# A change to a kernel

A Trainium2 kernel in Tile. Each change is traced through the code before it is run; then its result is given, and at the end why.

## The inputs

From the reference program:

~~~python
D_MODEL = 1024
BATCH = 1
SEQ = 1024
DEPTH = 1
DEC_BATCH = 8
DEC_SEQ = 8
PAST_LEN = 4096
PAGE_SIZE = 128
CONV_CH = D_MODEL
CONV_WIDTH = 31
N_SLOTS = 8
HEAD_DIM = 64
GROUPS = ((128, 1), (512, 4), (2048, 16))
N_GROUPS = len(GROUPS)
ATT_W = N_SLOTS * HEAD_DIM
QKV_W = N_GROUPS * ATT_W
Q_BLK = 128
ALPHA = (2.0 * DEPTH) ** 0.25
BETA = (8.0 * DEPTH) ** -0.25
LN_EPS = 1e-5
SPLITS = (CONV_CH, CONV_CH, CONV_CH, QKV_W, QKV_W, QKV_W, ATT_W, D_MODEL, D_MODEL)
IN_W = sum(SPLITS)
kernel_name = "gated_conformer_dilated_alibi_deepnorm_step"
_first_inputs = setup_inputs
_narrow_inputs = setup_inputs
~~~

The reference program's inputs, by name, type and shape:

~~~text
x_prompt: float32 [1, 1024, 1024]
x_sample: float32 [8, 8, 1024]
cache_kv_w128: float32 [8, 128, 2, 8, 64]
cache_kv_w512: float32 [8, 512, 2, 8, 64]
cache_kv_w2048: float32 [8, 2048, 2, 8, 64]
state_conv: float32 [8, 30, 1024]
w_in: float32 [1024, 10240]
b_in: float32 [10240]
conv_w: float32 [31, 1024]
conv_b: float32 [1024]
conv_ln_g: float32 [1024]
conv_ln_b: float32 [1024]
w_a: float32 [1024, 1024]
w_b: float32 [512, 1024]
w_out: float32 [1024, 1024]
ln_g: float32 [1024]
ln_b: float32 [1024]
~~~

## The kernel

This version passes the check below.

~~~python
from contextlib import ExitStack
import numpy as np
import concourse.bass as bass
from concourse import mybir
from concourse._compat import with_exitstack
F32 = mybir.dt.float32
F32R = mybir.dt.float32r
AF = mybir.ActivationFunctionType
ALU = mybir.AluOpType
AX = mybir.AxisListType
PSUM = bass.MemoryType.PSUM
DRAM = bass.MemoryType.DRAM
P = 128
D = 1024
KT = D // P
NP_ = 1024
NS = 64
NT = NP_ + NS
CHUNKS = ((0, 384), (384, 352), (736, 352))
GROUPS = ((128, 1), (512, 4), (2048, 16))
ALPHA = 2.0 ** 0.25
EPS = 1e-5
NEG = -1e30
F_AVAL, F_AGATE, F_ZA, F_Q, F_K, F_V, F_ZB, F_GA, F_GB = 0, 8, 16, 24, 36, 48, 60, 64, 72
TCKW = {"schedule_with_timeline_sim": True}
HP = 1500
LP = -800
BURSTS = (((0, 1), (2, 3), (4, 5), (6, 7)), ((0, 1, 2, 3), (4, 5), (6, 7)), ((0, 1, 2, 3), (4, 5, 6, 7)))
SYNC = mybir.DependencyInfo(mybir.DependencyClass.Sync, mybir.DependencyReason.DATA)
V_SLOTS = (14, 15, 16, 17, 19, 21, 22, 23)
B_CONV = (2, 4, 6, 8, 11)
W_CONV = ((5,), (6,), (7,), ())
@with_exitstack
def trunk_kernel(ctx, tc, I, O):
    nc = tc.nc
    sync, act, dve, pool, pe = nc.sync, nc.scalar, nc.vector, nc.gpsimd, nc.tensor
    const = ctx.enter_context(tc.tile_pool(name="const", bufs=1))
    xs = ctx.enter_context(tc.tile_pool(name="xs", bufs=1))
    wp = ctx.enter_context(tc.tile_pool(name="wp", bufs=2))
    sp = ctx.enter_context(tc.tile_pool(name="sp", bufs=1))
    hp = ctx.enter_context(tc.tile_pool(name="hp", bufs=1))
    tiny = ctx.enter_context(tc.tile_pool(name="tiny", bufs=2))
    psm = ctx.enter_context(tc.tile_pool(name="psm", bufs=1, space=PSUM))
    dram = ctx.enter_context(tc.tile_pool(name="dram", bufs=1, space=DRAM))
    uid = [0]
    def nm(s):
        uid[0] += 1
        return f"{s}_{uid[0]}"
    def slot(i, shape, dt=F32, n="s"):
        return sp.tile(shape, dt, tag=f"S{i}", name=nm(n))
    def xslot(i, shape, dt=F32R, n="x"):
        return xs.tile(shape, dt, tag=f"X{i}", name=nm(n))
    def half(tag, shape, bufs, dt=F32):
        return hp.tile(shape, dt, tag=tag, bufs=bufs, name=nm(tag))
    def mm_ps():
        return psm.tile([P, 512], F32, tag="mm", bufs=3, name=nm("mm"))
    def s_ps():
        return psm.tile([P, 2, 512], F32, tag="S", bufs=1, name=nm("S"))
    def pt_ps():
        return psm.tile([P, 512], F32, tag="PT", bufs=2, name=nm("PT"))
    def o_ps():
        return psm.tile([P, 512], F32, tag="O", bufs=1, name=nm("O"))
    raw_first = wp.tile([P, D], F32, tag="raw", name=nm("raw"))
    xraw = [slot(8 + k, [P, NT], n="xraw") for k in range(KT)]
    for q in range(4):
        w = slice(q * 256, (q + 1) * 256)
        sync.dma_start(out=raw_first[:, w], in_=I["w_in"][F_Q][:, w])
        for k in (2 * q, 2 * q + 1):
            sync.dma_start(out=xraw[k][:, :CHUNKS[0][1]], in_=I["xT"][:, k, :CHUNKS[0][1]])
    raw_second = wp.tile([P, D], F32, tag="raw", name=nm("raw"))
    sync.dma_start(out=raw_second, in_=I["w_in"][F_K])
    for c0, cn in CHUNKS[1:]:
        for k in range(KT):
            sync.dma_start(out=xraw[k][:, c0:c0 + cn], in_=I["xT"][:, k, c0:c0 + cn])
    xhi = [xslot(k, [P, NT]) for k in range(KT)]
    xlo = [xslot(8 + k, [P, NT]) for k in range(KT)]
    def split(dst_hi, dst_lo, src):
        h = act.activation(out=dst_hi, in_=src, func=AF.Copy)
        dve.tensor_tensor(out=dst_lo, in0=src, in1=dst_hi.bitcast(F32), op=ALU.subtract)
        return h
    def cload(name, shape):
        t = const.tile(shape, F32, name=nm(name))
        sync.dma_start(out=t, in_=I[name])
        return t
    def load_w(src, n, raw=None, parts=1):
        if raw is None:
            raw = wp.tile([P, D], F32, tag="raw", name=nm("raw"))
            sync.dma_start(out=raw[:, :n], in_=src)
        hi = wp.tile([P, D], F32R, tag="hi", name=nm("hi"))
        lo = wp.tile([P, D], F32R, tag="lo", name=nm("lo"))
        with tc.high_priority(HP):
            for i in range(0, n, n // parts):
                s = split(hi[:, i:i + n // parts], lo[:, i:i + n // parts], raw[:, i:i + n // parts])
            pace(s)
        return hi, lo
    copies = []
    for g, step in ((2, 255), (1, 252), (0, 120)):
        W = GROUPS[g][0]
        for b in range(8):
            for r in range(0, W - 8, step):
                copies.append((O[f"nb{g}"][b, r:r + step], I[f"cache{g}"][b, r + 8:r + 8 + step]))
    credit = [0.0, 0.0]
    def pace(ins):
        credit[0] += credit[1]
        while credit[0] >= 1.0 and copies:
            credit[0] -= 1.0
            dst, src = copies.pop(0)
            with tc.issue_after(ins.ins):
                act.dma_start(out=dst, in_=src)
    w0 = load_w(None, D, raw_first, parts=4)
    for ci, (c0, cn) in enumerate(CHUNKS):
        if ci == 1:
            w1 = load_w(None, D, raw_second)
        for k in range(KT):
            split(xhi[k][:, c0:c0 + cn], xlo[k][:, c0:c0 + cn], xraw[k][:, c0:c0 + cn])
    b_sb = cload("b_in", [P, 80])
    ident = cload("ident", [P, P])
    sel = cload("sel", [P, 32])
    hmask = cload("hmask", [P, 8])
    convw = cload("conv_w", [P, 8, 31])
    convb = cload("conv_b", [P, 8])
    clg = cload("conv_ln_g", [P, 8])
    clb = cload("conv_ln_b", [P, 8])
    ones = const.tile([P, P], F32, name="ones")
    pool.memset(ones, 1.0 / D)
    eps = const.tile([P, 1], F32, name="eps")
    pool.memset(eps, EPS)
    bq8 = const.tile([P, 12], F32, name="bq8")
    dve.tensor_scalar(out=bq8, in0=b_sb[:, F_Q:F_Q + 12], scalar1=0.125, scalar2=None, op0=ALU.mult)
    def proj_chunk(parts, c0, cn):
        ps = mm_ps()
        ops = []
        for hi, lo, xh, xl in parts:
            for k in range(len(xh)):
                w = slice(k * P, (k + 1) * P)
                x = slice(c0, c0 + cn)
                ops += [(hi[:, w], xh[k][:, x]), (hi[:, w], xl[k][:, x]), (lo[:, w], xh[k][:, x])]
        for i, (a, b) in enumerate(ops):
            pe.matmul(ps[:, :cn], a, b, start=(i == 0), stop=(i == len(ops) - 1))
        return ps[:, :cn]
    def proj(parts, evac):
        for ci, (c0, cn) in enumerate(CHUNKS):
            evac(ci, c0, cn, proj_chunk(parts, c0, cn))
    def in_proj(f, evac, w=None):
        hi, lo = w or load_w(I["w_in"][f], D)
        proj([(hi, lo, xhi, xlo)], evac)
    def to_tile(dst, f, d, q=False):
        bias = bq8[:, f - F_Q:f - F_Q + 1] if q else b_sb[:, f:f + 1]
        def ev(ci, c0, cn, ps):
            n = min(cn, NP_ - c0)
            parts = [(dst[:, :NP_].rearrange("p (r i) -> p r i", r=d)[:, :, c0 // d:(c0 + n) // d],
                      ps[:, :n].rearrange("p (i r) -> p r i", r=d))]
            if d == 1:
                parts = [(dst[:, c0:c0 + cn], ps)]
            elif n < cn:
                parts.append((dst[:, NP_:], ps[:, n:]))
            for o, i in parts:
                act.activation(out=o, in_=i, func=AF.Identity, bias=bias, scale=0.125 if q else 1.0)
        return ev
    attn = [None] * 4
    keep = [slot(18, [P, NT], n="keep"), None, slot(20, [P, NT], n="keep")]
    qs = keep[0][:, :12 * NS].rearrange("p (g n) -> p g n", g=12)
    vn = [keep[2][:96, 512 * w:512 * w + 512] for w in range(2)]
    usv = []
    qkv_i = [0]
    rot = {}
    def rotate(key, slots):
        i = rot.get(key, 0)
        rot[key] = i + 1
        return slots[i % len(slots)]
    def qtiles(g):
        out = []
        for t in range(8):
            if g == 0:
                q = slice(t * P, (t + 1) * P)
                k = slice(max(t - 1, 0) * P, (t + 1) * P)
                out.append((q, k, 2 if t else 1, [t - 1, t] if t else [t]))
            elif g == 1:
                n, r = divmod(t, 4)
                q = slice(256 * r + P * n, 256 * r + P * (n + 1))
                k = slice(256 * r, 256 * r + P * (n + 1))
                out.append((q, k, 1 + n, [r, 4 + r] if n else [r]))
            else:
                q = slice(t * P, (t + 1) * P)
                out.append((q, q, 1, [t]))
        return out
    vd = dram.tile([3, NP_, 512], F32, name="vd")
    XP = None
    def project_v(g):
        nonlocal XP
        if XP is None:
            XP = slot(10, [P, KT, 2, NS], F32R, n="xp")
            for k in range(KT):
                pool.tensor_copy(out=XP[:, k, 0], in_=xhi[k][:, NP_:])
                pool.tensor_copy(out=XP[:, k, 1], in_=xlo[k][:, NP_:])
        wh, wl = [], []
        for i in range(4):
            raw = wp.tile([P, D], F32, tag="raw", name=nm("raw"))
            sync.dma_start(out=raw, in_=I["w_v"][g, :, i * D:(i + 1) * D])
            hi = slot(V_SLOTS[2 * i], [P, 2, 512], F32R, n="vhi")
            lo = slot(V_SLOTS[2 * i + 1], [P, 2, 512], F32R, n="vlo")
            with tc.high_priority(HP):
                s = split(hi.rearrange("p a b -> p (a b)"), lo.rearrange("p a b -> p (a b)"), raw)
                pace(s)
            wh += [hi[:, j] for j in range(2)]
            wl += [lo[:, j] for j in range(2)]
        vb = slot(11, [P, 512], n="vb")
        sync.dma_start(out=vb, in_=I["b_v"][g:g + 1].to_broadcast([P, 512]))
        n0 = NP_ - min(GROUPS[g][0], NP_)
        for t in range(9):
            ps = mm_ps()
            st = slot(rotate("vst", (12, 13)), [P, 512], n="vst")
            if t < 8:
                c = slice(t * P, (t + 1) * P)
                ops = []
                for k in range(KT):
                    ops += [(xhi[k][:, c], wh[k]), (xhi[k][:, c], wl[k]), (xlo[k][:, c], wh[k])]
                for i, (a, b) in enumerate(ops):
                    pe.matmul(ps, a, b, start=(i == 0), stop=(i == len(ops) - 1))
                dve.tensor_tensor(out=st, in0=ps, in1=vb, op=ALU.add)
                pool.dma_start(out=vd[g, c], in_=st)
                if t * P >= n0:
                    pool.dma_start(out=O[f"vt{g}"][t * P - n0:(t + 1) * P - n0], in_=st)
            else:
                ops = [(XP[:, k].rearrange("p a n -> p (a n)"), w[k]) for k in range(KT) for w in (wh, wl)]
                for i, (a, b) in enumerate(ops):
                    pe.matmul(ps, a, b, start=(i == 0), stop=(i == len(ops) - 1))
                act.activation(out=st[:NS], in_=ps[NS:], func=AF.Copy)
                dve.tensor_tensor(out=st[:NS], in0=ps[:NS], in1=st[:NS], op=ALU.add)
                dve.tensor_tensor(out=st[:NS], in0=st[:NS], in1=vb[:NS], op=ALU.add)
                for w in range(2):
                    pool.tensor_copy(out=vn[w][32 * g:32 * g + 32], in_=st[32 * w:32 * w + 32])
                pool.dma_start(out=O[f"vt{g}"][NP_ - n0:], in_=st[:NS])
    def load_v(f, g):
        vt = slot(rotate("vt", (6, 7)), [P, 8, P], n="vt")
        src = vd[g, :, f * P:(f + 1) * P]
        if g == 0:
            sync.dma_start(out=vt, in_=src.rearrange("(t p) x -> p t x", p=P))
        elif g == 1:
            for n in range(2):
                sync.dma_start(out=vt[:, 4 * n:4 * n + 4],
                               in_=src[512 * n:512 * n + 512].rearrange("(i r) x -> i r x", r=4))
        else:
            d = src.rearrange("(i t b) x -> b i t x", t=8, b=2)
            for b in range(2):
                sync.dma_start(out=vt[64 * b:64 * b + 64], in_=d[b])
        return vt
    pipe = []
    def visit(burst=None):
        with tc.high_priority(700):
            gate = pipe[-1]["exp"] if pipe else None
            if pipe and "pts" not in pipe[-1]:
                transposes(pipe[-1])
            if len(pipe) == 2 or burst is None:
                values(pipe.pop(0), gate)
            if burst:
                scores(burst, gate)
                pipe.append(burst)
    def together(m, gate):
        tc.add_manual_dep(m.ins, gate.ins.name, SYNC, reason="the row starts complete")
    def scores(x, gate):
        un = x["unit"]
        g, q, k, st, tiles = un["g"], un["q"], un["k"], un["st"], un["tiles"]
        off, n = {}, 0
        for t in x["tiles"]:
            off[t] = n
            n += tiles[t][2] * P
        ps = s_ps()
        for t in x["tiles"]:
            qc, kc, nb, _ = tiles[t]
            for h in range(2):
                hs = slice(64 * h, 64 * h + 64)
                m = pe.matmul(ps[:, h, off[t]:off[t] + nb * P], q[hs, qc], k[hs, kc], start=True, stop=True)
                if gate is not None:
                    together(m, gate)
                    gate = None
        pr = half("P", [P, 2, 512], 2)
        for t in x["tiles"]:
            nk = tiles[t][2] * P
            b0 = 0 if g == 2 else 256 - nk
            c = slice(off[t], off[t] + nk)
            for h in range(2):
                dve.tensor_tensor_reduce(out=pr[:, h, c], in0=ps[:, h, c], in1=un["bias"][:, h, b0:b0 + nk],
                                         scale=-1.0, scalar=3e38, op0=ALU.add, op1=ALU.min,
                                         accum_out=st[:, t, h, 0:1])
        blocks = []
        for t in x["tiles"]:
            c = slice(off[t], off[t] + tiles[t][2] * P)
            for h in range(2):
                x["exp"] = act.activation(out=pr[:, h, c], in_=pr[:, h, c], func=AF.Exp, scale=-1.0,
                                          bias=st[:, t, h, 0:1], accum_out=st[:, t, h, 1:2])
                blocks += [(t, h, j, off[t] + j * P) for j in range(tiles[t][2])]
        x["pr"], x["blocks"] = pr, blocks
    def transposes(x):
        blocks = x["blocks"]
        pts = half("PT", [P, 8, P], 2)
        for i0 in range(0, len(blocks), 4):
            part = blocks[i0:i0 + 4]
            pp = pt_ps()
            for i, (t, h, j, c) in enumerate(part):
                m = pe.transpose(pp[:, i * P:(i + 1) * P], x["pr"][:, h, c:c + P], ident)
                if i0 + i == 0:
                    together(m, x["exp"])
            src = pp[:, :len(part) * P]
            dst = pts[:, i0:i0 + len(part)].rearrange("p a b -> p (a b)")
            if i0:
                x["evac"] = act.activation(out=dst, in_=src, func=AF.Copy)
            else:
                dve.tensor_copy(out=dst, in_=src)
        x["pts"] = pts
    def values(x, gate):
        un = x["unit"]
        g, og, vt = un["g"], un["og"], un["vt"]
        place = {b[:3]: i for i, b in enumerate(x["blocks"])}
        first = True
        for t in x["tiles"]:
            _, _, nb, vb = un["tiles"][t]
            if t % 4 == 0:
                un["po"] = o_ps()
            po = un["po"]
            oc = slice((t % 4) * P, (t % 4 + 1) * P)
            for j in range(nb):
                for h in range(2):
                    m = pe.matmul(po[64 * h:64 * h + 64, oc], vt[:, vb[j], 64 * h:64 * h + 64],
                                  x["pts"][:, place[t, h, j]], start=(j == 0), stop=(j == nb - 1))
                    if first:
                        together(m, x["evac"])
                        if gate is not None and gate is not x["exp"]:
                            together(m, gate)
                        first = False
            if t % 4 == 3:
                t4 = t // 4
                if g == 0:
                    dst, src = og[:, 512 * t4:512 * (t4 + 1)], po
                elif g == 1:
                    dst = og[:, 512 * t4:512 * (t4 + 1)].rearrange("p (i r) -> p r i", r=4)
                    src = po.rearrange("p (r i) -> p r i", r=4)
                else:
                    dst = og.rearrange("p (i c) -> p c i", c=16)[:, 8 * t4:8 * t4 + 8]
                    src = po.rearrange("p (c i) -> p c i", c=8)
                if t4:
                    act.activation(out=dst, in_=src, func=AF.Copy)
                else:
                    dve.tensor_copy(out=dst, in_=src)
        if t == 7 and g:
            s2 = un["st"].rearrange("p t h x -> p t (h x)")
            scr = un["scr"]
            if g == 1:
                d = scr.rearrange("(n i r) x -> i n (r x)", n=2, r=4)
                pool.dma_start(out=d, in_=s2.rearrange("p (n r) x -> p n (r x)", n=2))
            else:
                d = scr.rearrange("(i t b) x -> b i t x", t=8, b=2)
                for b in range(2):
                    pool.dma_start(out=d[b], in_=s2[64 * b:64 * b + 64])
    def prompt_attention(f, g, q, k, vt, scr):
        bias = half("bias", [P, 2, 256], 1)
        sync.dma_start(out=bias, in_=I["pbias"][g, f])
        st = tiny.tile([P, 8, 2, 2], F32, tag="st", bufs=4, name=nm("st"))
        og = slot(rotate("O", (8, 9, 10, 11)), [P, NP_], n="og")
        un = {"g": g, "q": q, "k": k, "vt": vt, "scr": scr, "bias": bias, "st": st, "og": og, "tiles": qtiles(g)}
        for b in BURSTS[g]:
            visit({"unit": un, "tiles": b})
        return og, st if g == 0 else scr
    def combine(f, res):
        stn = tiny.tile([P, 3, 8, 4], F32, tag="stn", bufs=1, name=nm("stn"))
        dve.tensor_copy(out=stn[:, 0].rearrange("p t x -> p (t x)"), in_=res[0][1].rearrange("p t h x -> p (t h x)"))
        for g in (1, 2):
            pool.dma_start(out=stn[:, g], in_=res[g][1].rearrange("(t p) x -> p t x", p=P))
        nmax = stn.rearrange("p g t (h x) -> p g t h x", x=2)[:, :, :, :, 0]
        lsum = stn.rearrange("p g t (h x) -> p g t h x", x=2)[:, :, :, :, 1]
        mn = tiny.tile([P, 8, 2], F32, tag="mn", name=nm("mn"))
        e = tiny.tile([P, 3, 8, 2], F32, tag="e", bufs=1, name=nm("e"))
        el = tiny.tile([P, 3, 8, 2], F32, tag="el", bufs=1, name=nm("el"))
        den = tiny.tile([P, 8, 2], F32, tag="den", name=nm("den"))
        w = tiny.tile([P, 3, 2, 8], F32, tag="w", name=nm("w"))
        dve.tensor_tensor(out=mn, in0=nmax[:, 0], in1=nmax[:, 1], op=ALU.min)
        dve.tensor_tensor(out=mn, in0=mn, in1=nmax[:, 2], op=ALU.min)
        for g in range(3):
            dve.tensor_tensor(out=e[:, g], in0=mn, in1=nmax[:, g], op=ALU.subtract)
        ef = e.rearrange("p g t h -> p (g t h)")
        act.activation(out=ef, in_=ef, func=AF.Exp)
        for g in range(3):
            dve.tensor_tensor(out=el[:, g], in0=e[:, g], in1=lsum[:, g], op=ALU.mult)
        dve.tensor_tensor(out=den, in0=el[:, 0], in1=el[:, 1], op=ALU.add)
        dve.tensor_tensor(out=den, in0=den, in1=el[:, 2], op=ALU.add)
        dve.reciprocal(out=den, in_=den)
        for g in range(3):
            dve.tensor_tensor(out=w[:, g].rearrange("p h t -> p t h"), in0=e[:, g], in1=den, op=ALU.mult)
        pw = pt_ps()
        pe.transpose(pw[:48, :P], w.rearrange("p g h t -> p (g h t)"), ident)
        wt = half("PT", [48, P], 2)
        act.activation(out=wt, in_=pw[:48, :P], func=AF.Copy)
        wd = dram.tile([3, 2, NP_], F32, name=nm("wd"))
        pool.dma_start(out=wd.rearrange("g h (t p) -> (g h t) p", p=P), in_=wt)
        at = attn[f]
        for g in range(3):
            wb = slot(rotate("W", (12, 13)), [P, NP_], n="wb")
            for h in range(2):
                pool.dma_start(out=wb[64 * h:64 * h + 64, :], in_=wd[g, h:h + 1, :].to_broadcast([64, NP_]))
            if g == 0:
                dve.tensor_tensor(out=at[:, :NP_], in0=res[g][0], in1=wb, op=ALU.mult)
            else:
                dve.tensor_tensor(out=wb, in0=res[g][0], in1=wb, op=ALU.mult)
                dve.tensor_tensor(out=at[:, :NP_], in0=at[:, :NP_], in1=wb, op=ALU.add)
    PAD = 30
    cvd = dram.tile([8, P, NT], F32, name="cvd")
    def conv_inputs(c):
        ub = slot(21 + c % 2, [P, PAD + NP_], n="ub")
        us = usv[c % 3]
        pool.memset(ub[:, :PAD], 0.0)
        sync.dma_start(out=us[:, :, :PAD], in_=I["state_conv"][c])
        wg = load_w(I["w_in"][F_AGATE + c], D)
        wv = load_w(I["w_in"][F_AVAL + c], D)
        b = b_sb[:, F_AVAL + c:F_AVAL + c + 1]
        bg = b_sb[:, F_AGATE + c:F_AGATE + c + 1]
        def spans(c0, cn):
            n = min(cn, NP_ - c0)
            out = [(slice(0, n), ub[:, PAD + c0:PAD + c0 + n], lambda a: a)]
            if n < cn:
                out.append((slice(n, cn), us[:, :, PAD:], lambda a: a.rearrange("p (b t) -> p b t", b=8)))
            return out
        for c0, cn in CHUNKS:
            ps = proj_chunk([(*wg, xhi, xlo)], c0, cn)
            for sl, dst, view in spans(c0, cn):
                act.activation(out=dst, in_=view(ps[:, sl]), func=AF.Sigmoid, bias=bg)
        for c0, cn in CHUNKS:
            ps = proj_chunk([(*wv, xhi, xlo)], c0, cn)
            for sl, dst, view in spans(c0, cn):
                dve.scalar_tensor_tensor(out=dst, in0=view(ps[:, sl]), scalar=b, in1=dst, op0=ALU.add, op1=ALU.mult)
        pool.dma_start(out=O["convp"][c], in_=ub[:, NP_:])
        pool.dma_start(out=O["convs"][c], in_=us[:, :, 8:])
        return ub, us
    def conv(c, ub, us):
        acc = slot(23, [P, NT], n="cv")
        accs = acc[:, NP_:].rearrange("p (b t) -> p b t", b=8)
        for j in range(31):
            w = convw[:, c, j:j + 1]
            if j == 0:
                cb = convb[:, c:c + 1]
                dve.tensor_scalar(out=acc[:, :NP_], in0=ub[:, :NP_], scalar1=w, scalar2=cb, op0=ALU.mult, op1=ALU.add)
                dve.tensor_scalar(out=accs, in0=us[:, :, :8], scalar1=w, scalar2=cb, op0=ALU.mult, op1=ALU.add)
            else:
                dve.scalar_tensor_tensor(out=acc[:, :NP_], in0=ub[:, j:j + NP_], scalar=w, in1=acc[:, :NP_],
                                         op0=ALU.mult, op1=ALU.add)
                dve.scalar_tensor_tensor(out=accs, in0=us[:, :, j:j + 8], scalar=w, in1=accs,
                                         op0=ALU.mult, op1=ALU.add)
        pool.dma_start(out=cvd[c], in_=acc)
    snew = dram.tile([3, 8, NS, NS], F32, name="snew")
    def sample_new_scores(f, g, q, k):
        t = half("sb", [NS, 2, NS], 2)
        ps = s_ps()
        for h in range(2):
            hs = slice(64 * h, 64 * h + 64)
            pe.matmul(ps[:NS, h, :NS], q[hs, NP_:], k[hs, NP_:], start=True, stop=True)
        act.activation(out=t, in_=ps[:NS, :, :NS], func=AF.Copy)
        pool.dma_start(out=snew[g, 2 * f:2 * f + 2].rearrange("h q k -> q h k"), in_=t)
    todo = []
    units = [(f, g) for f in range(4) for g in range(3)]
    qk = {}
    def project_qk(u):
        first = w01.pop() if w01 else None
        f, g = units[u]
        i3, d = g * 4 + f, GROUPS[g][1]
        new = [slot(rotate("qkv", (0, 1, 2, 3, 4, 5)), [P, NT], n="qkv") for _ in range(2)]
        evs = [to_tile(new[0], F_Q + i3, d, q=True), to_tile(new[1], F_K + i3, d)]
        if first:
            for c0, cn in CHUNKS:
                for (w, ev) in zip(first, evs):
                    ev(0, c0, cn, proj_chunk([(*w, xhi, xlo)], c0, cn))
        else:
            in_proj(F_Q + i3, evs[0])
            in_proj(F_K + i3, evs[1])
        pool.tensor_copy(out=qs[:, i3, :], in_=new[0][:, NP_:])
        t = new[1]
        dst, n = O[f"kt{g}"][f], min(GROUPS[g][0], NP_)
        if g == 1:
            pool.dma_start(out=dst[:, :n].rearrange("p (r i) -> p r i", r=4),
                           in_=t[:, :NP_].rearrange("p (r i) -> p r i", r=4)[:, :, P:])
            pool.dma_start(out=dst[:, n:], in_=t[:, NP_:])
        else:
            pool.dma_start(out=dst, in_=t[:, NP_ - n:])
        qk[u] = new
    w01 = [(w0, w1)]
    project_qk(0)
    project_qk(1)
    project_v(0)
    credit[1] = 1.7
    for u, (f, g) in enumerate(units):
        if g == 0:
            res = []
        q, k = qk.pop(u)
        sample_new_scores(f, g, q, k)
        scr = None if g == 0 else dram.tile([NP_, 4], F32, name=nm("scr"))
        res.append(prompt_attention(f, g, q, k, load_v(f, g), scr))
        if g == 0 and todo:
            combine(*todo.pop())
        if u + 2 < len(units):
            project_qk(u + 2)
        if u < 2:
            project_v(u + 1)
            if u == 1:
                keep[1] = slot(19, [P, NT], n="keep")
                usv += [keep[i][:, c:c + 304].rearrange("p (b t) -> p b t", b=8)
                        for i, c in ((0, 12 * NS), (1, 0), (1, 304))]
        if u in B_CONV:
            c = B_CONV.index(u)
            cu = conv_inputs(c)
            with tc.high_priority(LP):
                conv(c, *cu)
        if g == 2:
            attn[f] = slot(14 + f, [P, NT], n="attn")
            todo.append((f, res))
    visit()
    visit()
    sbias = slot(6, [P, D], n="sbias")
    sync.dma_start(out=sbias, in_=I["sbias"])
    qf = slot(7, [P, 4, 2, P], n="qf01")
    qf2 = slot(8, [P, 512], n="qf2").rearrange("p (f n) -> p f n", f=4)
    pool.memset(qf, 0.0)
    pool.memset(qf2, 0.0)
    def qfull(g):
        return qf[:, :, g] if g < 2 else qf2
    kvs = [0, 1, 2, 5]
    odt = []
    def kv_load(src, shape):
        t = slot(rotate("kv", kvs), shape, n="kv")
        landed.append(sync.dma_start(out=t, in_=src))
        return t
    landed = []
    def after_load(m):
        tc.add_manual_dep(m.ins, landed[-1].ins.name, SYNC, reason="the burst starts complete")
    def sample_scores(pr):
        w = pr // 2
        nb = half("bias", [P, 96], 1)
        sync.dma_start(out=nb, in_=I["nbias"][:, pr])
        sn = half("sb", [P, 3, 32], 2)
        for r in range(4):
            for g in range(3):
                sync.dma_start(out=sn[32 * r:32 * r + 32, g],
                               in_=snew[g, :, 16 * pr + r:16 * pr + 16:4, 32 * w:32 * w + 32].rearrange("h j k -> j h k"))
        sn = sn.rearrange("p g k -> p (g k)")
        for g in range(3):
            for h2 in range(2):
                hs = slice(64 * h2, 64 * h2 + 64)
                for f in range(4):
                    pool.tensor_copy(
                        out=qfull(g)[hs, f].rearrange("p (r j h) -> p r j h", r=4, j=4)[:, :, :, 2 * f + h2],
                        in_=qs[hs, g * 4 + f, 16 * pr:16 * pr + 16].rearrange("p (j r) -> p r j", r=4))
        ps = s_ps()
        s3, s21 = ps[:, 0], ps[:, 1]
        for f in range(4):
            kt = [kv_load(I["g3k"][pr, f, r2], [P, 2, 512]) for r2 in range(2)]
            for r in range(4):
                rr = slice(32 * r, 32 * r + 32)
                m = pe.matmul(s3[rr, :], qfull(2)[:, f, rr], kt[r // 2][:, r % 2], start=(f == 0), stop=(f == 3),
                              tile_position=(0, rr.start))
                if r == 0:
                    after_load(m)
        for f in range(4):
            kt = kv_load(I["g2k"][pr, f], [P, 4, 256])
            for r in range(4):
                rr = slice(32 * r, 32 * r + 32)
                pe.matmul(s21[rr, :256], qfull(1)[:, f, rr], kt[:, r], start=(f == 0), stop=(f == 3),
                          tile_position=(0, rr.start))
        kt = kv_load(I["g1k"][pr], [P, 4, 256])
        for f in range(4):
            pe.matmul(s21[:, 256:], qfull(0)[:, f], kt[:, f], start=(f == 0), stop=(f == 3))
        s32 = half("P", [P, 2, 512], 2)
        sx = [s32[:, 0], s32[:, 1], sn]
        mx = tiny.tile([P, 8], F32, tag="mx", name=nm("mx"))
        for i, (ps, n, bi) in enumerate(((s3, 512, sbias[:, :512]), (s21, 512, sbias[:, 512:]),
                                         (sn, 96, nb))):
            dve.tensor_tensor_reduce(out=sx[i], in0=ps[:, :n], in1=bi, scale=-1.0, scalar=3e38,
                                     op0=ALU.add, op1=ALU.min, accum_out=mx[:, i:i + 1])
        dve.tensor_reduce(out=mx[:, 3:4], in_=mx[:, 0:3], axis=AX.X, op=ALU.min)
        for i in range(3):
            act.activation(out=sx[i], in_=sx[i], func=AF.Exp, scale=-1.0, bias=mx[:, 3:4],
                           accum_out=mx[:, 4 + i:5 + i])
        dve.tensor_reduce(out=mx[:, 7:8], in_=mx[:, 4:7], axis=AX.X, op=ALU.add)
        dve.reciprocal(out=mx[:, 7:8], in_=mx[:, 7:8])
        return sx, mx
    def sample_values(pr, sx, mx):
        ptw = half("PT", [P, 2, 4, P], 2)
        pts = [ptw[:, 0], ptw[:, 1]]
        for i in range(2):
            pp = pt_ps()
            for j in range(4):
                pe.transpose(pp[:, j * P:(j + 1) * P], sx[i][:, j * P:(j + 1) * P], ident)
            dve.tensor_copy(out=pts[i].rearrange("p a b -> p (a b)"), in_=pp)
        pp = pt_ps()
        pe.transpose(pp[:96, :P], sx[2], ident)
        ptn = half("sb", [96, P], 2)
        act.activation(out=ptn, in_=pp[:96, :P], func=AF.Copy)
        po = o_ps()
        for j in range(4):
            vt = [kv_load(I["g3v"][pr, j, r2], [P, 2, 512]) for r2 in range(2)]
            for r in range(4):
                rr = slice(32 * r, 32 * r + 32)
                m = pe.matmul(po[rr, :], pts[0][:, j, rr], vt[r // 2][:, r % 2], start=(j == 0), stop=False,
                              tile_position=(0, rr.start), skip_group_check=True)
                if r == 0:
                    after_load(m)
        for b2 in range(2):
            vt = [kv_load(I["g2v"][pr, b2, r2], [P, 2, 512]) for r2 in range(2)]
            for r in range(4):
                rr = slice(32 * r, 32 * r + 32)
                m = pe.matmul(po[rr, :], pts[1][:, b2, rr], vt[r // 2][:, r % 2], start=False, stop=False,
                              tile_position=(0, rr.start), skip_group_check=True)
                if r == 0:
                    after_load(m)
        vt = kv_load(I["g1v"][pr], [P, 2, 512])
        for b2 in range(2):
            pe.matmul(po, pts[1][:, 2 + b2], vt[:, b2], start=False, stop=False, skip_group_check=True)
        pe.matmul(po, ptn, vn[pr // 2], start=False, stop=True, skip_group_check=True)
        od = odt[pr // 2][:, pr % 2]
        dve.scalar_tensor_tensor(out=od.rearrange("p (h d) -> p h d", h=8),
                                 in0=po.rearrange("p (h d) -> p h d", h=8), scalar=mx[:, 7:8],
                                 in1=hmask.unsqueeze(2).to_broadcast([P, 8, 64]),
                                 op0=ALU.mult, op1=ALU.mult)
    def sample_out():
        pa = o_ps()
        for pr in range(4):
            pe.matmul(pa[32 * pr:32 * pr + 32], sel, odt[pr // 2][:, pr % 2], start=True, stop=True,
                      tile_position=(0, 32 * pr))
        tok = half("P", [P, 512], 2)
        dve.tensor_copy(out=tok, in_=pa)
        pt = pt_ps()
        for f in range(4):
            pe.transpose(pt[:, f * P:(f + 1) * P], tok[:, f * P:(f + 1) * P], ident)
        for f in range(4):
            act.activation(out=attn[f][:, NP_:].rearrange("p (a t) -> p a t", a=4),
                           in_=pt[:, f * P:(f + 1) * P].rearrange("p (a t) -> p a t", a=4)[:, :, :16], func=AF.Copy)
    sga = dram.tile([8, P, NT], F32, name="sga")
    sgb = dram.tile([8, P, NT], F32, name="sgb")
    def gated(f, func, i):
        st = slot(i, [P, NT], n="gst")
        def ev(ci, c0, cn, ps):
            act.activation(out=st[:, c0:c0 + cn], in_=ps, func=func, bias=b_sb[:, f:f + 1])
        in_proj(f, ev)
        return st
    def gate(f, dst):
        pool.dma_start(out=dst, in_=gated(f, AF.Sigmoid, rotate("gst", (3, 4))))
    gates = [(F_GB + i, sgb[i]) for i in range(8)] + [(F_GA + i, sga[i]) for i in range(8)]
    credit[1] = 0.0
    for pr in range(4):
        sc = sample_scores(pr)
        if pr == 0:
            combine(*todo.pop())
            kvs += [9, 10, 11]
            odt += [slot(12 + i, [P, 2, 512], n="od") for i in range(2)]
        for c in W_CONV[pr]:
            u = conv_inputs(c)
            with tc.high_priority(LP):
                conv(c, *u)
        sample_values(pr, *sc)
        for _ in range(4):
            gate(*gates.pop(0))
    sample_out()
    credit[1] = 1.25
    cv = []
    for c in range(8):
        t = slot(6 + c, [P, NT], n="cv")
        sync.dma_start(out=t, in_=cvd[c])
        cv.append(t)
    def chan_mean(parts):
        tot = slot(0, [P, NT], n="tot")
        dve.tensor_tensor(out=tot, in0=parts[0], in1=parts[1], op=ALU.add)
        for x in parts[2:]:
            dve.tensor_tensor(out=tot, in0=tot, in1=x, op=ALU.add)
        return tot
    tot = chan_mean(cv)
    mean = slot(1, [P, NT], n="mean")
    for c0, cn in CHUNKS:
        ps = o_ps()
        pe.matmul(ps[:, :cn], ones, tot[:, c0:c0 + cn], start=True, stop=True)
        act.activation(out=mean[:, c0:c0 + cn], in_=ps[:, :cn], func=AF.Copy)
    vtot = slot(2, [P, NT], n="vtot")
    for c in range(8):
        dve.tensor_tensor(out=cv[c], in0=cv[c], in1=mean, op=ALU.subtract)
        if c == 0:
            act.activation(out=vtot, in_=cv[c], func=AF.Square)
        else:
            sq = slot(rotate("sq", (3, 0)), [P, NT], n="sq")
            act.activation(out=sq, in_=cv[c], func=AF.Square)
            dve.tensor_tensor(out=vtot, in0=vtot, in1=sq, op=ALU.add)
    rstd = slot(1, [P, NT], n="rstd")
    var = slot(3, [P, NT], n="var")
    tmp = slot(0, [P, NT], n="tmp")
    for c0, cn in CHUNKS:
        ps = o_ps()
        s = slice(c0, c0 + cn)
        pe.matmul(ps[:, :cn], ones, vtot[:, s], start=True, stop=True)
        dve.tensor_scalar(out=var[:, s], in0=ps[:, :cn], scalar1=EPS, scalar2=None, op0=ALU.add)
        act.activation(out=tmp[:, s], in_=var[:, s], func=AF.Sqrt)
        dve.reciprocal(out=rstd[:, s], in_=tmp[:, s])
    def newton(y, v, t):
        dve.tensor_tensor(out=t, in0=y, in1=y, op=ALU.mult)
        dve.tensor_tensor(out=t, in0=t, in1=v, op=ALU.mult)
        dve.tensor_scalar(out=t, in0=t, scalar1=-0.5, scalar2=1.5, op0=ALU.mult, op1=ALU.add)
        dve.tensor_tensor(out=y, in0=y, in1=t, op=ALU.mult)
    newton(rstd, var, tmp)
    for c in range(8):
        dve.tensor_tensor(out=cv[c], in0=cv[c], in1=rstd, op=ALU.mult)
        act.activation(out=cv[c], in_=cv[c], func=AF.Silu, scale=clg[:, c:c + 1], bias=clb[:, c:c + 1])
    hb_slots = (18, 19, 20, 21, 22, 23, 14, 15)
    hbh, hbl = [], []
    for f in range(4):
        hh = slot(hb_slots[2 * f], [P, NT], F32R, n="hbh")
        hl = slot(hb_slots[2 * f + 1], [P, NT], F32R, n="hbl")
        def ev(ci, c0, cn, ps, f=f, hh=hh, hl=hl):
            s = slice(c0, c0 + cn)
            z = half("sb", [P, 384], 2)
            act.activation(out=z[:, :cn], in_=ps, func=AF.Silu, bias=b_sb[:, F_ZB + f:F_ZB + f + 1])
            dve.tensor_tensor(out=z[:, :cn], in0=z[:, :cn], in1=attn[f][:, s], op=ALU.mult)
            split(hh[:, s], hl[:, s], z[:, :cn])
        in_proj(F_ZB + f, ev)
        hbh.append(hh)
        hbl.append(hl)
    for c in range(8):
        dve.tensor_tensor(out=cv[c], in0=cv[c], in1=gated(F_ZA + c, AF.Silu, (4, 5, 16, 17)[c % 4]), op=ALU.mult)
    def ld(tag, src, c0, cn):
        t = half(tag, [P, 384], 2)
        sync.dma_start(out=t[:, :cn], in_=src[:, c0:c0 + cn])
        return t[:, :cn]
    tf = []
    for i in range(8):
        hi, lo = load_w(I["w_b"][i], 512)
        t = slot((0, 1, 2, 3, 16, 17, 4, 5)[i], [P, NT], n="tf")
        sg = [ld(rotate("sg", ("P", "PT")), sgb[i], c0, cn) for c0, cn in CHUNKS]
        def ev(ci, c0, cn, ps, t=t, sg=sg):
            dve.tensor_tensor(out=t[:, c0:c0 + cn], in0=ps, in1=sg[ci], op=ALU.mult)
        proj([(hi, lo, hbh, hbl)], ev)
        tf.append(t)
    hah, hal = [], []
    for c in range(8):
        hh, hl = xslot(c, [P, NT]), xslot(8 + c, [P, NT])
        split(hh, hl, cv[c])
        hah.append(hh)
        hal.append(hl)
    for i in range(8):
        hi, lo = load_w(I["w_a"][i], D)
        sg = [ld(rotate("sg", ("P", "PT")), sga[i], c0, cn) for c0, cn in CHUNKS]
        def ev(ci, c0, cn, ps, t=tf[i], sg=sg):
            dve.tensor_tensor(out=sg[ci], in0=ps, in1=sg[ci], op=ALU.mult)
            dve.tensor_tensor(out=t[:, c0:c0 + cn], in0=t[:, c0:c0 + cn], in1=sg[ci], op=ALU.add)
        proj([(hi, lo, hah, hal)], ev)
    woh, wol = [], []
    wo_slots = (18, 19, 20, 21, 22, 23, 14, 15, 6, 7, 8, 9, 10, 11, 12, 13)
    for k in range(8):
        raw = wp.tile([P, D], F32, tag="raw", name=nm("raw"))
        sync.dma_start(out=raw, in_=I["w_out"][:, k])
        h = slot(wo_slots[2 * k], [P, D], F32R, n="woh")
        l = slot(wo_slots[2 * k + 1], [P, D], F32R, n="wol")
        pace(split(h, l, raw))
        woh.append(h)
        wol.append(l)
    lng = xslot(0, [P, D], F32, n="lng")
    lnb = xslot(1, [P, D], F32, n="lnb")
    sync.dma_start(out=lng, in_=I["ln_g"].to_broadcast([P, D]))
    sync.dma_start(out=lnb, in_=I["ln_b"].to_broadcast([P, D]))
    while copies:
        dst, src = copies.pop(0)
        act.dma_start(out=dst, in_=src)
    for t in range(9):
        n = min(P, NT - t * P)
        mh = wp.tile([P, 8, P], F32R, tag="hi", name=nm("mh"))
        ml = wp.tile([P, 8, P], F32R, tag="lo", name=nm("ml"))
        for k in range(8):
            split(mh[:, k, :n], ml[:, k, :n], tf[k][:, t * P:t * P + n])
        xr = wp.tile([P, D], F32, tag="raw", name=nm("xr"))
        sync.dma_start(out=xr[:n], in_=I["x"][t * P:t * P + n])
        r = xslot(8 + t % 2, [P, D], F32, n="r")
        bs = tiny.tile([P, 2, 6], F32, tag="bs", name=nm("bs"))
        for hf in range(2):
            ps = mm_ps()
            s = slice(512 * hf, 512 * hf + 512)
            ops = []
            for k in range(8):
                ops += [(mh[:, k, :n], woh[k][:, s]), (mh[:, k, :n], wol[k][:, s]), (ml[:, k, :n], woh[k][:, s])]
            for i, (a, b) in enumerate(ops):
                pe.matmul(ps[:n], a, b, start=(i == 0), stop=(i == len(ops) - 1))
            dve.scalar_tensor_tensor(out=r[:n, s], in0=xr[:n, s], scalar=ALPHA, in1=ps[:n], op0=ALU.mult, op1=ALU.add)
            dve.bn_stats(out=bs[:n, hf], in_=r[:n, s])
        mv = tiny.tile([P, 8], F32, tag="mv", name=nm("mv"))
        dve.bn_aggr(out=mv[:n, 0:2], in_=bs[:n])
        dve.tensor_scalar(out=mv[:n, 2:3], in0=mv[:n, 1:2], scalar1=EPS, scalar2=None, op0=ALU.add)
        act.activation(out=mv[:n, 3:4], in_=mv[:n, 2:3], func=AF.Sqrt)
        dve.reciprocal(out=mv[:n, 4:5], in_=mv[:n, 3:4])
        newton(mv[:n, 4:5], mv[:n, 2:3], mv[:n, 5:6])
        y = xslot(10 + t % 2, [P, D], F32, n="y")
        for hf in range(2):
            s = slice(512 * hf, 512 * hf + 512)
            dve.scalar_tensor_tensor(out=y[:n, s], in0=r[:n, s], scalar=mv[:n, 0:1], in1=lng[:n, s],
                                     op0=ALU.subtract, op1=ALU.mult)
            dve.scalar_tensor_tensor(out=y[:n, s], in0=y[:n, s], scalar=mv[:n, 4:5], in1=lnb[:n, s],
                                     op0=ALU.mult, op1=ALU.add)
            sync.dma_start(out=O["y"][t * P:t * P + n, s], in_=y[:n, s])
def _tables():
    slopes = 2.0 ** (-np.arange(1, 9, dtype=np.float64))
    i = np.arange(P)[:, None]
    j = np.arange(256)[None, :]
    pb = np.full((3, 4, P, 2, 256), NEG, np.float64)
    for g, (w, dil) in enumerate(GROUPS):
        for h in range(8):
            f, hh = divmod(h, 2)
            if g < 2:
                delta = i + P - j
                ok = (delta >= 0) & (delta <= P)
                pb[g, f, :, hh] = np.where(ok, -slopes[h] * delta * dil, NEG)
            else:
                jj = j[:, :P]
                dist = dil * (i - jj)
                ok = (dist >= 0) & (i // 64 == jj // 64)
                pb[g, f, :, hh, :P] = np.where(ok, -slopes[h] * dist, NEG)
    row = np.arange(P)
    r, b2, th, h = row // 32, (row // 16) % 2, (row // 8) % 2, row % 8
    t = 4 * th + r
    sl = slopes[h][:, None]
    sb = np.full((P, 1024), NEG, np.float64)
    c = np.arange(512)
    ok = (c // 256 == b2[:, None]) & ((c // 128) % 2 == th[:, None])
    sb[:, :512] = np.where(ok, -sl * (2048 - 16 * (c % 128)), NEG)
    c = np.arange(256)
    ok = (c // 128 == b2[:, None]) & (c % 128 >= th[:, None])
    sb[:, 512:768] = np.where(ok, -sl * (512 + 4 * th[:, None] - 4 * (c % 128)), NEG)
    ok = (c // 128 == b2[:, None]) & (c % 128 >= t[:, None])
    sb[:, 768:] = np.where(ok, -sl * (128 + t[:, None] - c % 128), NEG)
    nb = np.full((P, 4, 3, 32), NEG, np.float64)
    for pr in range(4):
        c = 32 * (pr // 2) + np.arange(32)
        for g, (w, dil) in enumerate(GROUPS):
            dist = t[:, None] - c % 8
            ok = (c // 8 == 2 * pr + b2[:, None]) & (dist >= 0) & (dist % dil == 0)
            nb[:, pr, g] = np.where(ok, -sl * dist, NEG)
    sel = np.zeros((P, 32))
    sel[row, b2 * 8 + t] = 1.0
    hm = np.zeros((P, 8))
    hm[row, h] = 1.0
    f = np.float32
    return {"pbias": pb.astype(f), "sbias": sb.astype(f), "nbias": nb.reshape(P, 4, 96).astype(f),
            "sel": sel.astype(f), "hmask": hm.astype(f), "ident": np.eye(P, dtype=f)}
def _layout(a):
    c = np.ascontiguousarray
    x = np.concatenate([a["x_prompt"].reshape(NP_, D), a["x_sample"].reshape(NS, D)])
    z = {"x": x, "xT": c(x.T.reshape(KT, P, NT).transpose(1, 0, 2))}
    def wtile(w):
        k, n = w.shape
        return c(w.reshape(k // P, P, n // P, P).transpose(2, 1, 0, 3).reshape(n // P, P, k))
    z["w_in"] = wtile(a["w_in"])
    z["w_v"] = c(a["w_in"][:, F_V * P:F_ZB * P].reshape(KT, P, 3, 512).transpose(2, 1, 0, 3)).reshape(3, P, KT * 512)
    z["b_v"] = c(a["b_in"][F_V * P:F_ZB * P].reshape(3, 512))
    z["w_a"] = wtile(a["w_a"])
    z["w_b"] = wtile(a["w_b"])
    z["w_out"] = c(a["w_out"].reshape(KT, P, D).transpose(1, 0, 2))
    z["b_in"] = c(a["b_in"].reshape(80, P).T)
    z["conv_w"] = c(a["conv_w"].reshape(31, 8, P).transpose(2, 1, 0))
    for n in ("conv_b", "conv_ln_g", "conv_ln_b"):
        z[n] = c(a[n].reshape(8, P).T)
    z["ln_g"] = a["ln_g"].reshape(1, D)
    z["ln_b"] = a["ln_b"].reshape(1, D)
    z["state_conv"] = c(a["state_conv"].reshape(8, 30, 8, P).transpose(2, 3, 0, 1))
    ch = [a["cache_kv_w128"], a["cache_kv_w512"], a["cache_kv_w2048"]]
    for g in range(3):
        z[f"cache{g}"] = ch[g].reshape(8, GROUPS[g][0], D)
    k3 = ch[2].reshape(4, 2, 128, 16, 2, 512)[:, :, :, :8].reshape(4, 2, 128, 2, 4, 2, 512)
    z["g3k"] = c(k3[..., 0, :].reshape(4, 2, 128, 2, 2, 2, 4, P).transpose(0, 6, 4, 7, 5, 1, 3, 2)).reshape(4, 4, 2, P, 2, 512)
    z["g3v"] = c(k3[..., 1, :].reshape(4, 2, 128, 2, 2, 2, 512).transpose(0, 1, 3, 4, 2, 5, 6)).reshape(4, 4, 2, P, 2, 512)
    k2 = ch[1].reshape(4, 2, 128, 4, 2, 512)
    z["g2k"] = c(k2[..., 0, :].reshape(4, 2, 128, 4, 4, P).transpose(0, 4, 5, 3, 1, 2)).reshape(4, 4, P, 4, 256)
    z["g2v"] = c(k2[..., 1, :].reshape(4, 2, 128, 2, 2, 512).transpose(0, 1, 3, 2, 4, 5))
    k1 = ch[0].reshape(4, 2, 128, 2, 512)
    z["g1k"] = c(k1[..., 0, :].reshape(4, 2, 128, 4, P).transpose(0, 4, 3, 1, 2)).reshape(4, P, 4, 256)
    z["g1v"] = c(k1[..., 1, :].transpose(0, 2, 1, 3))
    z.update(_tables())
    return z
_OUTS = {"y": (NT, D), "convp": (8, P, 30), "convs": (8, P, 8, 30)}
for _g, (_w, _d) in enumerate(GROUPS):
    _OUTS[f"kt{_g}"] = (4, P, min(_w, NP_) + NS)
    _OUTS[f"vt{_g}"] = (min(_w, NP_) + NS, 512)
    _OUTS[f"nb{_g}"] = (8, _w - 8, D)
def _unlayout(o):
    c = np.ascontiguousarray
    res = [o["y"][:NP_].reshape(1, NP_, D), o["y"][NP_:].reshape(8, 8, D)]
    kv = []
    for g, (w, _) in enumerate(GROUPS):
        k = min(w, NP_)
        t = o[f"kt{g}"]
        if g:
            d = GROUPS[g][1]
            t = np.concatenate([t[..., :k].reshape(4, P, d, k // d).swapaxes(2, 3).reshape(4, P, k), t[..., k:]], axis=2)
        t = c(t.transpose(2, 0, 1)).reshape(k + NS, 8, 64)
        kv.append(np.stack([t, o[f"vt{g}"].reshape(k + NS, 8, 64)], axis=1))
        res.append(c(kv[g][:k]).reshape(1, k, 2, 8, 64))
    res.append(c(o["convp"].transpose(2, 0, 1)).reshape(1, 30, D))
    for g, (w, _) in enumerate(GROUPS):
        k = min(w, NP_)
        old = o[f"nb{g}"].reshape(8, w - 8, 2, 8, 64)
        res.append(np.concatenate([old, kv[g][k:].reshape(8, 8, 2, 8, 64)], axis=1))
    res.append(c(o["convs"].transpose(2, 3, 0, 1)).reshape(8, 30, D))
    return tuple(res)
def kernel(**inputs):
    import concourse.bacc as _bacc
    import concourse.tile as _tile
    from concourse.bass_utils import run_bass_kernel_spmd as _run
    nc = _bacc.Bacc("TRN2", target_bir_lowering=False, num_devices=1, dynamic_dma_scratch_size=4096)
    arrays = _layout({k: np.asarray(v) for k, v in inputs.items()})
    ins = {k: nc.dram_tensor(f"in_{k}_dram", v.shape, mybir.dt.from_np(v.dtype), kind="ExternalInput").ap()
           for k, v in arrays.items()}
    outs = {k: nc.dram_tensor(f"out_{k}_dram", s, F32, kind="ExternalOutput").ap() for k, s in _OUTS.items()}
    with _tile.TileContext(nc, **TCKW) as tc:
        trunk_kernel(tc, ins, outs)
    nc.finalize()
    r = _run(nc, [{f"in_{k}_dram": v for k, v in arrays.items()}], core_ids=[0])
    return _unlayout({k: np.asarray(r.results[0][f"out_{k}_dram"]) for k in _OUTS})
~~~

## The check

Each version is built for the chip and then run in the instruction-level simulator with its race detector on. The run must end, and the outputs must be finite and agree with the reference within bounds. A version can fail by a data race, a semaphore race, a deadlock, NaN or inf, wrong values, a read of memory that it has not written, or a refusal by the build. The simulator fills memory that was never written with NaN and refuses most reads of bytes that still belong to an earlier tile. Tile gives a tile its slot at its first write; tiles of one tag take their slots in the order in which the code first writes them, while other ready work may be reordered; a deadlock over slots is found when the kernel is built.

## Change 1, to the kernel above

~~~diff
--- before.py
+++ after.py
@@ -529,6 +529,19 @@
     landed = []
     def after_load(m):
         tc.add_manual_dep(m.ins, landed[-1].ins.name, SYNC, reason="the burst starts complete")
+    tiles = []
+    for pr in range(4):
+        tiles += [[(I["g3k"][pr, f, r2], [P, 2, 512]) for r2 in range(2)] for f in range(4)]
+        tiles += [[(I["g2k"][pr, f], [P, 4, 256])] for f in range(4)]
+        tiles += [[(I["g1k"][pr], [P, 4, 256])]]
+        tiles += [[(I["g3v"][pr, j, r2], [P, 2, 512]) for r2 in range(2)] for j in range(4)]
+        tiles += [[(I["g2v"][pr, b2, r2], [P, 2, 512]) for r2 in range(2)] for b2 in range(2)]
+        tiles += [[(I["g1v"][pr], [P, 2, 512])]]
+    loaded = []
+    def take():
+        while tiles and len(loaded) < 2:
+            loaded.append([kv_load(*t) for t in tiles.pop(0)])
+        return loaded.pop(0)
     def sample_scores(pr):
         w = pr // 2
         nb = half("bias", [P, 96], 1)
@@ -549,7 +562,7 @@
         ps = s_ps()
         s3, s21 = ps[:, 0], ps[:, 1]
         for f in range(4):
-            kt = [kv_load(I["g3k"][pr, f, r2], [P, 2, 512]) for r2 in range(2)]
+            kt = take()
             for r in range(4):
                 rr = slice(32 * r, 32 * r + 32)
                 m = pe.matmul(s3[rr, :], qfull(2)[:, f, rr], kt[r // 2][:, r % 2], start=(f == 0), stop=(f == 3),
@@ -557,14 +570,18 @@
                 if r == 0:
                     after_load(m)
         for f in range(4):
-            kt = kv_load(I["g2k"][pr, f], [P, 4, 256])
+            kt, = take()
             for r in range(4):
                 rr = slice(32 * r, 32 * r + 32)
-                pe.matmul(s21[rr, :256], qfull(1)[:, f, rr], kt[:, r], start=(f == 0), stop=(f == 3),
-                          tile_position=(0, rr.start))
-        kt = kv_load(I["g1k"][pr], [P, 4, 256])
+                m = pe.matmul(s21[rr, :256], qfull(1)[:, f, rr], kt[:, r], start=(f == 0), stop=(f == 3),
+                              tile_position=(0, rr.start))
+                if r == 0:
+                    after_load(m)
+        kt, = take()
         for f in range(4):
-            pe.matmul(s21[:, 256:], qfull(0)[:, f], kt[:, f], start=(f == 0), stop=(f == 3))
+            m = pe.matmul(s21[:, 256:], qfull(0)[:, f], kt[:, f], start=(f == 0), stop=(f == 3))
+            if f == 0:
+                after_load(m)
         s32 = half("P", [P, 2, 512], 2)
         sx = [s32[:, 0], s32[:, 1], sn]
         mx = tiny.tile([P, 8], F32, tag="mx", name=nm("mx"))
@@ -593,7 +610,7 @@
         act.activation(out=ptn, in_=pp[:96, :P], func=AF.Copy)
         po = o_ps()
         for j in range(4):
-            vt = [kv_load(I["g3v"][pr, j, r2], [P, 2, 512]) for r2 in range(2)]
+            vt = take()
             for r in range(4):
                 rr = slice(32 * r, 32 * r + 32)
                 m = pe.matmul(po[rr, :], pts[0][:, j, rr], vt[r // 2][:, r % 2], start=(j == 0), stop=False,
@@ -601,16 +618,18 @@
                 if r == 0:
                     after_load(m)
         for b2 in range(2):
-            vt = [kv_load(I["g2v"][pr, b2, r2], [P, 2, 512]) for r2 in range(2)]
+            vt = take()
             for r in range(4):
                 rr = slice(32 * r, 32 * r + 32)
                 m = pe.matmul(po[rr, :], pts[1][:, b2, rr], vt[r // 2][:, r % 2], start=False, stop=False,
                               tile_position=(0, rr.start), skip_group_check=True)
                 if r == 0:
                     after_load(m)
-        vt = kv_load(I["g1v"][pr], [P, 2, 512])
+        vt, = take()
         for b2 in range(2):
-            pe.matmul(po, pts[1][:, 2 + b2], vt[:, b2], start=False, stop=False, skip_group_check=True)
+            m = pe.matmul(po, pts[1][:, 2 + b2], vt[:, b2], start=False, stop=False, skip_group_check=True)
+            if b2 == 0:
+                after_load(m)
         pe.matmul(po, ptn, vn[pr // 2], start=False, stop=True, skip_group_check=True)
         od = odt[pr // 2][:, pr % 2]
         dve.scalar_tensor_tensor(out=od.rearrange("p (h d) -> p h d", h=8),
~~~

### Trace

1. Hunks in order.
   - Hunk 1 adds the list `tiles` (load descriptors for four `pr` rounds), the list `loaded`, and `take()`, which calls `kv_load` ahead of use. It touches key `"kv"` of `rotate`, tags S0, S1, S2, S5 and later S9, S10, S11, and the sync queue.
   - Hunk 2 makes the `g3k` tiles come from `take()`.
   - Hunk 3 makes `g2k` and `g1k` come from `take()` and adds an `after_load` on the first matmul of each. It touches PSUM tag S.
   - Hunk 4 makes `g3v` come from `take()`; tag O.
   - Hunk 5 makes `g2v` and `g1v` come from `take()`, with an `after_load` on the first `g1v` matmul.

2. Names. `tiles` and `pr` are now assigned in the body of `trunk_kernel`. `scores` assigns its own `tiles` and `pr`, `prompt_attention` uses only the dictionary key, and `sample_scores` takes `pr` as a parameter. The inner comprehension variables stay local. `loaded` and `tiles` are mutated, never rebound, so no `nonlocal` is needed. Nothing breaks here.

3. Does the order of descriptors match the order of consumption? Per round there are 4 groups of two for `g3k`, 4 of one for `g2k`, 1 of one for `g1k`, 4 of two for `g3v`, 2 of two for `g2v` and 1 of one for `g1v`. That is 16 groups and 8+4+1+8+4+1 = 26 tiles. `sample_scores` takes 4+4+1 = 9 and `sample_values` 4+2+1 = 7, in the same order. The shapes equal those of the removed lines, and `kt, = take()` unpacks the one-element groups. At the end of round 3 `tiles` is empty, `loaded` holds one group, and `loaded.pop(0)` still succeeds. Contents are correct.

4. Slots in round 0 with `kvs = [0, 1, 2, 5]`. `rotate` returns `slots[i % len(slots)]`, and only `kv_load` uses the key `"kv"`.
   - Take 1 loads group 0 (i=0,1: S0, S1) and group 1 (i=2,3: S2, S5), and returns group 0. `after_load` names i=3. That load waits for no kv tile, so the matmul can start.
   - Take 2 loads group 2 (i=4,5: S0, S1) and returns group 1. The load waits for the readers of group 0, which are earlier matmuls. Group 1's first matmul waits for i=5. No cycle.
   - Take 4 loads group 4 (i=8: S0) and returns group 3 (i=6,7: S2, S5). S0 was read by group 2. No cycle.
   - Takes 5 to 7 load i=9, 10, 11 (S1, S2, S5) while returning i=8, 9, 10. Take 8 loads i=12 (S0) and returns i=11 (S5). All are distinct from what is returned.
   - Take 9 is the `g1k` one. `loaded` holds group 8 (i=12, S0), so it loads group 9, the first `g3v` pair: i=13, 13%4=1, S1; and i=14, 14%4=2, S2. It returns group 8. The previous holders of S1 and S2 are i=9 and i=10, both consumed.

5. After `sample_scores(0)` the driver runs `kvs += [9, 10, 11]`. The same list object grows to `[0, 1, 2, 5, 9, 10, 11]`, and the counter now stands at 15, with group 9 loaded but unread in S1 and S2. Does the modulus change send the next loads onto unread tiles?
   - `sample_values(0)`, j=0: `take()` finds one group in `loaded`, so it loads group 10 first. i=15: 15%7=1, `kvs[1]` = 1, S1. i=16: 16%7=2, `kvs[2]` = 2, S2.
   - It then returns group 9, in S1 and S2. Both slots collide.
   The old code had all 13 loads consumed in trace order before the list grew, so no live tile crossed the change.

6. What does the collision do? Pool `sp` has `bufs=1`, so each tag has one slot. The tile of i=16 gets S2 only when tile i=14 is released, and a release depends on all accessors of i=14. Those are the matmuls r=2 and r=3 of j=0 (`vt[r // 2]` with r//2 = 1). Likewise i=15 needs the release of i=13, after r=0 and r=1.
   The matmul r=0 carries `after_load(m)`, and `landed[-1]` is now the DMA of i=16. So r=0 waits for DMA i=16, which waits for r=2 and r=3.

7. Could r=2 and r=3 be placed before r=0, dissolving the ring? All four write the same tile `po`, one PSUM bank, on partitions 0-31, 32-63, 64-95 and 96-127. Their data regions are disjoint, so this deserves a look. Dependencies inside a PSUM tensor are tracked at bank level, with two TensorE instructions of one bank kept in queue order. So r=2 stays behind r=0, and r=0 stays behind DMA i=16. The ring is r=0 → DMA i=16 → release of i=14 → r=2, r=3 → r=0. The printed lines do not show the tracker's own code, so a small doubt remains: if r=2 and r=3 were free to move, the ring would open.

8. Would wrong data be read instead? The new tile cannot be written before the old one is released, so group 9's bytes in S1 and S2 are not overwritten while unread. The failure is waiting, not stale data.

9. The remaining takes, had j=0 passed. j=1 loads i=17,18 (17%7=3: S5; 18%7=4: S9) and returns S1, S2. Afterwards a window of at most four consecutive indices modulo 7 never repeats, so no further collision occurs. Only the boundary at the growth of `kvs` is harmful.

10. Do S9, S10 and S11 conflict with other holders? They held `og` tiles. `combine(*todo.pop())` is traced before the list grows, so their readers precede. `odt` takes S12 and S13, last held by `wb`. The `cv` tiles of S6 to S13 come after `sample_out`.

11. The new `after_load` on `g2k` and `g1k` in round 0: group 8's matmul waits for DMA i=14, whose slot S2 was held by i=10, read by `g2k` f=2. That finishes earlier. In later rounds the prefetched `g3v` pair depends only on earlier kv matmuls, and the prefetch at the end of `sample_values` (the next round's `g3k`) likewise.

12. Weighing. Values, shapes and operands are legal, and no new race appears. The one fault is certain in its slot numbers: i=15,16 fall on S1,S2 while i=13,14 sit there unread, and the first reader, r=0, is told to wait for i=16, the load that needs S2, which r=2 and r=3 have yet to read. The forecast is a slot deadlock, found when the kernel is built.

Verdict before the run: it deadlocks (chance of passing: 4 in 100).

### Result

The version deadlocked.

~~~text
DeadlockException: Deadlock detected!
Tile cv_1016_9057 (needed by I-9058, InstDMACopy from kernel.py::682) is waiting for a slot of tag 'S8' of pool 'sp' (bufs=1); all of that tag's slots are held by qf2_694_6153.
Tile cv_1014_9053 (needed by I-9054, InstDMACopy from kernel.py::682) is waiting for a slot of tag 'S6' of pool 'sp' (bufs=1); all of that tag's slots are held by sbias_692_6150.
Tile cv_1015_9055 (needed by I-9056, InstDMACopy from kernel.py::682) is waiting for a slot of tag 'S7' of pool 'sp' (bufs=1); all of that tag's slots are held by qf01_693_6152.
Tile kv_749_6578 (needed by I-6579, InstDMACopy from kernel.py::527) is waiting for a slot of tag 'S1' of pool 'sp' (bufs=1); all of that tag's slots are held by kv_711_6256.
Tile kv_750_6580 (needed by I-6581, InstDMACopy from kernel.py::527) is waiting for a slot of tag 'S2' of pool 'sp' (bufs=1); all of that tag's slots are held by kv_712_6258.
Tile kv_758_6612 (needed by I-6613, InstDMACopy from kernel.py::527) is waiting for a slot of tag 'S5' of pool 'sp' (bufs=1); all of that tag's slots are held by kv_751_6586.
Tile kv_759_6618 (needed by I-6619, InstDMACopy from kernel.py::527) is waiting for a slot of tag 'S9' of pool 'sp' (bufs=1); all of that tag's slots are held by kv_752_6588.
Tile kv_760_6624 (needed by I-6625, InstDMACopy from kernel.py::527) is waiting for a slot of tag 'S10' of pool 'sp' (bufs=1); all of that tag's slots are held by kv_753_6594.
Tile kv_793_7016 (needed by I-7017, InstDMACopy from kernel.py::527) is waiting for a slot of tag 'S0' of pool 'sp' (bufs=1); all of that tag's slots are held by kv_755_6602.
Tile kv_761_6626 (needed by I-6627, InstDMACopy from kernel.py::527) is waiting for a slot of tag 'S11' of pool 'sp' (bufs=1); all of that tag's slots are held by kv_754_6596.
Tile bias_948_8512 (needed by I-8513, InstDMACopy from kernel.py::548) is waiting for a slot of tag 'bias' of pool 'hp' (bufs=1); all of that tag's slots are held by bias_869_7744.
[cut]
~~~

## Trying a fix

Steps 5 and 6 found it: `kv_749` and `kv_750` are loads 15 and 16, waiting for S1 and S2 under the unread `kv_711` and `kv_712`, loads 13 and 14. The grown list must continue the rotation from load 15, so the growth line is where to mend it.

~~~diff
--- before.py
+++ after.py
@@ -666,5 +666,5 @@
         if pr == 0:
             combine(*todo.pop())
-            kvs += [9, 10, 11]
+            kvs[:] = [2, 9, 10, 11, 5, 0, 1]
             odt += [slot(12 + i, [P, 2, 512], n="od") for i in range(2)]
         for c in W_CONV[pr]:
~~~

Loads 15 to 18 now take S9, S10, S11 and S5, then S0, S1 and S2 follow. Any four consecutive loads have distinct tags, so no prefetch waits for its own reader. The slot set and space are unchanged. S9 and S10 wait for the reads of `og` in `combine`, traced earlier. The remaining risk is a hidden ordering fault from the added waits on prefetched loads, which looks small. Chance of passing: 87 in 100.

The patched version passed the check.

The run confirms that the reordered list removes the ring; the patched version was not run on a chip. The patch cures the fault: only the slot sequence changes, and the look-ahead and its waits stay. It gives up generality, since the literal order fits a counter of 15. The slot choice in `kv_load` is another place to mend. The added `after_load` calls were not tested alone.

## Why change 1 failed

Pool `sp` has `bufs=1`, so a tag is free only after its holder's last reader, and neither a reader of the holder nor a matmul that this reader must follow may wait for the load that needs the slot. Here the readers of load 14, r=2 and r=3, carry no such wait themselves; they follow r=0, which does. The rule comes from the slot allocation and the order of the matmuls together with the explicit wait in `after_load`. In the original kernel all 13 loads issued before the list grew, those of `sample_scores(0)`, had their readers in the code before that line.

On a chip. The build stops while the instructions are being ordered, so no program exists and nothing reaches a chip.

The trace in hindsight. The forecast was right, and by the real cause. Steps 5 and 6 decided it, and both hold.

Step 7 rested on the tracker's unprinted code for the order of the four `po` matmuls. The deadlock shows that this order did not open the ring. Step 9's view that only the boundary is harmful fits the pass of the patched version, though that version uses another slot sequence; the old sequence beyond j=0 was not run to its end.

To carry over. When loads are moved ahead of their use in a rotation indexed by a counter modulo a list's length, find every place where the list grows and compute the slots of the loads on both sides of it. Then check whether a tile still unread must be released by a matmul that is tied to the newer load, or by one that must follow such a matmul.
